# A change to a kernel

A Trainium2 kernel in Tile. Each change is traced through the code before it is run; then its result is given, and at the end why.

## The inputs

From the reference program:

~~~python
D_MODEL = 2048
BATCH = 1
SEQ = 512
DEPTH = 1
CHUNK = 64
Q_BLOCK = 128
HEAD_DIM = 128
N_HEADS_DIFF = D_MODEL // (2 * HEAD_DIM)
DIFF_QK_DIM = HEAD_DIM // 2
N_HEADS_SB = D_MODEL // (2 * HEAD_DIM)
DIFF_WIDTH = N_HEADS_DIFF * HEAD_DIM
SB_WIDTH = N_HEADS_SB * HEAD_DIM
MIX_WIDTH = DIFF_WIDTH + SB_WIDTH
IN_COLS = 3 * DIFF_WIDTH + 3 * SB_WIDTH
N_MEM = 256
N_HEADS_MEM = 4
MEM_HEAD_DIM = D_MODEL // N_HEADS_MEM
D_FF = ((8 * D_MODEL // 3 + 255) // 256) * 256
N_BUCKETS = 32
MAX_DISTANCE = 128
EPS = 1e-6
kernel_name = "hybrid_diff_stickbreak_chunk_encoder"
_drawn_inputs = setup_inputs
def setup_inputs(seed: int = 0) -> dict:
    key = jax.random.key(seed)
    ks = jax.random.split(key, 24)
    f32 = jnp.float32
    def w(k, shape, fan_in):
        return jax.random.normal(k, shape, f32) * (fan_in ** -0.5)
    def gain(k, shape):
        return 1.0 + 0.05 * jax.random.normal(k, shape, f32)
    return {
        "x": jax.random.normal(ks[0], (BATCH, SEQ, D_MODEL), f32),
        "mem": jax.random.normal(ks[1], (BATCH, N_MEM, D_MODEL), f32),
        "w_in": w(ks[2], (DEPTH, D_MODEL, IN_COLS), D_MODEL),
        "w_out": w(ks[3], (DEPTH, MIX_WIDTH, D_MODEL), MIX_WIDTH),
        "rel_bias": 0.5 * jax.random.normal(ks[4], (N_BUCKETS, N_HEADS_DIFF), f32),
        "lambda_q1": 0.1 * jax.random.normal(ks[5], (DEPTH, DIFF_QK_DIM), f32),
        "lambda_k1": 0.1 * jax.random.normal(ks[6], (DEPTH, DIFF_QK_DIM), f32),
        "lambda_q2": 0.1 * jax.random.normal(ks[7], (DEPTH, DIFF_QK_DIM), f32),
        "lambda_k2": 0.1 * jax.random.normal(ks[8], (DEPTH, DIFF_QK_DIM), f32),
        "diff_sub_gain": gain(ks[9], (DEPTH, HEAD_DIM)),
        "sb_gain": gain(ks[10], (DEPTH, HEAD_DIM)),
        "g_mix_pre": gain(ks[11], (DEPTH, D_MODEL)),
        "g_mix_post": gain(ks[12], (DEPTH, D_MODEL)),
        "w_mq": w(ks[13], (DEPTH, D_MODEL, D_MODEL), D_MODEL),
        "w_mkv": w(ks[14], (DEPTH, D_MODEL, 2 * D_MODEL), D_MODEL),
        "w_mo": w(ks[15], (DEPTH, D_MODEL, D_MODEL), D_MODEL),
        "g_mem_kv": gain(ks[16], (DEPTH, D_MODEL)),
        "g_mem_pre": gain(ks[17], (DEPTH, D_MODEL)),
        "g_mem_post": gain(ks[18], (DEPTH, D_MODEL)),
        "w_gate_up": w(ks[19], (DEPTH, D_MODEL, 2 * D_FF), D_MODEL),
        "w_down": w(ks[20], (DEPTH, D_FF, D_MODEL), D_FF),
        "g_ffn_pre": gain(ks[21], (DEPTH, D_MODEL)),
        "g_ffn_post": gain(ks[22], (DEPTH, D_MODEL)),
    }
def setup_inputs(seed=0):
    import zlib
    import numpy as np
    out = dict(_drawn_inputs(seed))
    spreads = {}
    factors = {'lambda_q1': 8.0, 'lambda_k2': 2.843}
    for name, (base, spread) in spreads.items():
        noise = np.random.default_rng([zlib.crc32(name.encode()), seed]).standard_normal(out[name].shape)
        drawn = base * np.exp(spread * noise) if base else spread * noise
        out[name] = __import__('jax').numpy.asarray(drawn.astype(out[name].dtype))
    for name, factor in factors.items():
        out[name] = (out[name] * factor).astype(out[name].dtype)
    return out
~~~

## The kernel

This version passes the check below. Parts that the changes do not touch are left out, as marked.

~~~python
import math
from collections import deque
from contextlib import ExitStack
import numpy as np
import concourse.bass as bass
import concourse.tile as tile
from concourse import mybir
from concourse._compat import with_exitstack
F32 = mybir.dt.float32
F32R = mybir.dt.float32r
BF16 = mybir.dt.bfloat16
AF = mybir.ActivationFunctionType
ALU = mybir.AluOpType
AX = mybir.AxisListType
PSUM = bass.MemoryType.PSUM
DRAM = bass.MemoryType.DRAM
P = 128
D = 2048
S = 512
M = 256
KT = D // P
NT = S // P
NCB = D // 512
HD = 8
# ... lines 25 to 29 left out
LAM_INIT = 0.8 - 0.6 * math.exp(-0.3 * 0)
# ... lines 31 to 34 left out
NE = 3
TW = 640
NR = 5
NW = 8
ORDER = (1, 2, 5, 3, 6, 7, 4)
ORDER_DN = (1, 5, 6, 3, 7, 2, 4)
ORDER_END = (1, 5, 2, 6, 3, 7, 4)
MAKE = {1: ("load", (0, 0)), 2: ("load", (1, 0)), 3: ("load", (1, 1)), 5: ("add", 1, (0, 1)),
        6: ("add", 5, (1, 1)), 7: ("add", 3, (0, 1)), 4: ("add", 6, (1, 0))}
END_CB = (3, 3, 2, 2)
END_WAIT = 0.0
# ... lines 46 to 51 stand in the diff
SY, SZ, SL = 9, 4, 11.0
TI = 0.5
CH = 8.0, 2.0
XN, MN = 4, 2
G_MIX, G_KV, G_DIFF, G_SB, G_MEM, G_FFN, G_ALL = 0, 16, 32, 33, 34, 50, 66
GP_MIX, GP_MEM, GP_FFN = range(3)
class Weights:
    def __init__(self, nc, raw, parts, chunks):
        self.nc, self.parts, self.chunks = nc, parts, chunks
        self.free = deque((raw[:, i], len(chunks)) for i in range(NR))
        self.raw, self.held, self.ready = {}, {}, {}
        self.n = self.loaded = self.nsplit = 0
        self.adds, self.sums, self.kept, self.ahead = {}, {}, set(), {}
        for n, (_, how, *x) in enumerate(chunks):
            if how == "add":
                self.adds[x[0]] = n
            elif how == "sum" and x[1] > n:
                self.ahead[x[2]] = n
                if x[2] != x[0]:
                    self.kept.add(x[0])
            elif how == "sum":
                self.kept.add(x[0])
                self.sums[x[1]] = n
    def more(self, tiles, mark, until=None):
        for t in tiles:
            self.nc.vector.tensor_copy(t[:, 0:1], mark[:, 0:1])
            self.free.append((t, len(self.chunks) if until is None else until))
    def load(self, last):
# ... lines 80 to 92 left out
    def split(self, n):
        if n < len(self.chunks):
# ... lines 95 to 101 left out
            if n in self.sums:
                m = self.sums[n]
                t, _ = self.raw[m] = self.held.pop(self.chunks[m][2])
# ... lines 105 to 135 left out
class Side:
    def __init__(self):
        self.q = deque()
        self.wait, self.time = 0, 0.0
    def add(self, gen):
        self.q.append(gen)
    def force(self):
        try:
            w = next(self.q[0]) or 0
            self.wait, self.time = (0, w) if isinstance(w, float) else (w, 0.0)
        except StopIteration:
            self.q.popleft()
    def step(self, us):
        self.time = max(0.0, self.time - us)
        if self.wait:
            self.wait -= 1
        elif self.time == 0 and self.q:
            n = len(self.q)
            self.force()
            if len(self.q) < n and self.q:
                self.force()
    def drain(self):
        while self.q:
            self.force()
        self.wait, self.time = 0, 0.0
# ... lines 161 to 164 left out
def encoder_kernel(ctx: ExitStack, tc: tile.TileContext, a: dict, out: bass.AP):
    nc = tc.nc
    wpool = ctx.enter_context(tc.tile_pool(name="wpool", bufs=1))
    bigp = ctx.enter_context(tc.tile_pool(name="bigp", bufs=1))
    cpool = ctx.enter_context(tc.tile_pool(name="cpool", bufs=1))
# ... lines 170 to 173 left out
    dram = ctx.enter_context(tc.tile_pool(name="dram", bufs=1, space=DRAM))
    cnt = [0]
    def nm(s):
        cnt[0] += 1
        return f"{s}_{cnt[0]}"
    def u(dt=F32, s="u"):
        return upool.tile([P, 512], dt, tag="u", name=nm(s))
    def fu(s):
# ... lines 182 to 188 stand in the diff
        return small[:, used[0] - n : used[0]]
    def st(n=1):
        return const(n)
    def ps():
        return pspool.tile([P, 512], F32, tag="ps", name=nm("ps"))
    def mm(o, l, r, start, stop):
        nc.tensor.matmul(o, l, r, start=start, stop=stop, skip_group_check=True)
    def split(h, l, src, pin=lambda ins: ins):
        pin(nc.scalar.copy(h, src))
        pin(nc.vector.tensor_tensor(l, src, h.bitcast(F32), op=ALU.subtract))
    pin = tc.keep_in_program_order
    def split_scaled(h, l, src, scale):
        nc.scalar.activation(h, src, AF.Copy, scale=scale)
        nc.vector.scalar_tensor_tensor(
            l, src, scale, h.bitcast(F32), op0=ALU.mult, op1=ALU.subtract
        )
    dma = nc.sync.dma_start
    chunks = []
    def ws(name, cts):
        for ct in cts:
            for half in range(2):
                chunks.append(((name, ct, half), "load", a[name][ct, half]))
    def wm(name, cb, cs):
        for c in cs:
            chunks.append(((name, cb, c), "load", a[name][cb, c]))
    def wf(name, cbs, c0, n, order, make, again=False):
        def block(c, kh, nh):
            return a[name][cbs[nh], c0 + halves(n)[kh][c]]
        for i in order:
            how, *x = make[i]
            for c in range(n):
                key = (name, cbs, c0 + c)
                if how == "load":
                    x_ = tuple(block(c, *b) for b in x)
                elif how == "add":
                    x_ = (at[*key, x[0]], block(c, *x[1]))
                    if again and i == 5:
                        x_ = (block(c, 0, 0), x_[1])
                else:
                    later_ = lambda p: len(chunks) + (order.index(p) - order.index(i)) * n
                    x_ = tuple(at[*key, p] if (*key, p) in at else later_(p) for p in x)
                    x_ += (at[*key, order[order.index(i) - 1]],)
                at[*key, i] = len(chunks)
                chunks.append(((*key, i), "load" if again and i == 5 else how, *x_))
# ... lines 233 to 241 left out
    col_pairs = [(0, 1), (2, 3)]
    dn_c0 = [2 * sum(DOWN[:b]) for b in range(len(DOWN))]
    ws("w_mk", range(KT))
    ws("w_mv", range(KT))
    for cbs in col_pairs:
        wf("w_v", cbs, 0, 4, ORDER, MAKE)
    n_v = len(chunks)
# ... lines 249 to 257 stand in the diff
        wm("w_mo", cb, range(8))
    for cbs in gu_cbs[:NE]:
        wf("w_gu", cbs, 0, 4, ORDER[:2], MAKE)
    for j, cbs in enumerate(gu_cbs):
        wf("w_gu", cbs, 0, 4, ORDER[2 if j < NE else 0 :], MAKE, 0 < j < NE)
    for b, n in enumerate(DOWN):
        for cbs in col_pairs:
            if (b, cbs) == (len(DOWN) - 1, col_pairs[-1]):
                wf("w_dn", cbs, dn_c0[b], n, ORDER_END, MAKE_END)
            else:
                wf("w_dn", cbs, dn_c0[b], n, ORDER_DN, MAKE_DN)
# ... lines 269 to 289 stand in the diff
    nlam = const(1)
    gdiff = const(1)
    junk = cpool.tile([P, 512], F32, name="junk")
    rbm = const(M)
    big = bigp.tile([P, 2, KT, S], F32R, name="big")
    dma(gains, a["gains"])
    W.load(0)
    memraw, memhl = {}, {}
    for k2 in range(8):
        memraw[k2] = u(s="memraw")
        dma(memraw[k2], a["memT"][k2])
        if k2 in (3, 7):
            W.load(1 if k2 == 3 else 2)
    trif = u(s="trif")
    tab = cpool.tile([32, HD], F32, name="tab")
# ... lines 305 to 307 left out
    def split_mem(kt):
        raw = memraw[kt // 2].rearrange("p (a b) -> p a b", a=2)[:, kt % 2]
        t = u2(s="memhl")
        split_scaled(t[:, 0], t[:, 1], raw, gains[:, G_KV + kt : G_KV + kt + 1])
# ... lines 312 to 317 left out
    for kt in range(8):
# ... lines 319 to 321 left out
    for kt in range(8, 16):
        split_mem(kt)
    def pow_rstd(dst, ss, n):
        t = st(n)
        nc.vector.tensor_scalar(t, ss, 1.0 / D, EPS, op0=ALU.mult, op1=ALU.add)
        nc.gpsimd.tensor_tensor(dst, t, mhalf[:, 0:n], op=ALU.pow)
# ... lines 328 to 340 left out
    def setup_mem():
        dma(ident, a["ident"])
        ss = st(8)
# ... lines 344 to 359 left out
    def in_form(i, k2, src, pin=lambda ins: ins):
        if i in HOMES_IN or i == 0:
            a_, b_ = HOMES_IN.get(i, HOMES_IN[5])
            k = 8 * a_ + 2 * k2
            h, l = (big[:, x, k : k + 2, b_ * M : (b_ + 1) * M] for x in range(2))
        else:
            h, l = u2(s="inh"), u2(s="inl")
        split(h, l, src, pin)
        infs[i, k2] = (h, l)
    def sub2(o, x, y):
        return nc.vector.tensor_tensor(o, x, y, op=ALU.subtract)
    def setup_gen():
# ... lines 372 to 375 left out
        nc.gpsimd.dma_start(lam[:, 0:256], a["lam"].partition_broadcast(P))
        yield 8
        nc.vector.tensor_copy(ident_b, ident)
        nc.vector.tensor_copy(ntri_r, trif[:, 0:P])
        nc.vector.tensor_copy(mask_b, trif[:, P : 3 * P])
        nc.vector.tensor_copy(ones_r, ones)
        nc.vector.tensor_scalar(nones_r, ones, -1.0, None, op0=ALU.mult)
        nc.vector.tensor_scalar(
            gdiff, gains[:, G_DIFF : G_DIFF + 1], 1.0 - LAM_INIT, None, op0=ALU.mult
        )
        yield 0
        ss, ss2, rs, s4 = st(8), st(8), st(4), st(4)
        xs = [u(s="xnat") for _ in range(XN)]
        for n in range(16):
            t, c = divmod(n, 4)
            x = xs[n % XN]
            dma(x, a["x"][t * P : (t + 1) * P, c * 512 : (c + 1) * 512])
            dst = (ss if t < 2 else ss2)[:, n % 8 : n % 8 + 1]
            nc.scalar.activation(junk, x, AF.Square, accum_out=dst)
            yield 1
        for i, s_ in enumerate((ss, ss2)):
            nc.vector.tensor_reduce(
                s4[:, 2 * i : 2 * i + 2],
                s_.rearrange("p (a b) -> p a b", b=4),
                axis=AX.X,
                op=ALU.add,
            )
        pow_rstd(rs, s4, 4)
        xT = {}
        def load_xT(n):
            if n < 16:
                k2, a_, th = n // 4, n // 2 % 2, n % 2
                xT[k2, a_, th] = u2(F32, "xT")
# ... lines 409 to 414 left out
        for k2 in range(4):
            for n in range(4):
                a_, th = divmod(n, 2)
# ... lines 418 to 428 left out
            a11, a21, a12, a22 = (xT.pop((k2, a_, th)) for a_ in range(2) for th in range(2))
# ... lines 430 to 450 left out
        nc.vector.tensor_tensor(pv, lv[:, :, 0], lv[:, :, 1], op=ALU.mult)
        sm, e, ex = st(2), st(2), st(2)
        nc.vector.tensor_reduce(sm, pv, axis=AX.X, op=ALU.add)
        nc.vector.memset(e, math.e)
        nc.gpsimd.tensor_tensor(ex, e, sm, op=ALU.pow)
        nc.vector.tensor_tensor(nlam, ex[:, 1:2], ex[:, 0:1], op=ALU.subtract)
        nc.vector.tensor_scalar(nlam, nlam, -LAM_INIT, None, op0=ALU.add)
        yield 0
        dma(tb_d[:, 0:512], tb0[0:HD])
        dma(tb_d[:, 512:TW], tb1[0:HD, 0:P])
        spread_bias(0)
    def spread_bias(h):
# ... lines 463 to 468 stand in the diff
        for half in range(2):
            wh, wl = W.get((name, ct, half))
            wh = wh.rearrange("p (a b) -> p a b", a=8)
            wl = wl.rearrange("p (a b) -> p a b", a=8)
            for k in range(8):
                kt = half * 8 + k
                mt = memhl[kt]
                mm(p, wh[:, k], mt, start=(kt == 0), stop=False)
                mm(p[:, 0:M], wl[:, k], mt[:, 0], start=False, stop=(kt == KT - 1))
                if k == 3:
                    fill()
            if half == 0:
                fill()
        t = u(s="memev")
        nc.scalar.copy(t[:, 0:M], p[:, M:512])
        nc.vector.tensor_tensor(t[:, 0:M], p[:, 0:M], t[:, 0:M], op=ALU.add)
        unscaled.append((t, dst))
        while rbm_done and unscaled:
            t, dst = unscaled.popleft()
            nc.vector.tensor_tensor(t[:, M:512], t[:, 0:M], rbm, op=ALU.mult)
            dma(dst, t[:, M:512])
            marks.append(t)
        fill()
    side.add(setup_mem())
    side.add(setup_gen())
    for ct in range(KT):
        mem_ticks("w_mk", ct, kT_d[ct])
    for ct in range(KT):
# ... lines 497 to 503 stand in the diff
            wh, wl = W.get((name, ct, half))
            wh = wh.rearrange("p (a b) -> p a b", a=8)
            wl = wl.rearrange("p (a b) -> p a b", a=8)
            for k in range(8):
                kt = half * 8 + k
                xh, xl = big[:, 0, kt], big[:, 1, kt]
                mm(p, wh[:, k], xh, start=(kt == 0), stop=False)
                mm(p, wh[:, k], xl, start=False, stop=False)
                mm(p, wl[:, k], xh, start=False, stop=(kt == KT - 1))
                if kt < KT - 1:
                    fill(0.68)
        return p
    def proj_hl(name, ct, scale):
        p = ws_proj(name, ct)
        h, l = u(F32R, "ph"), u(F32R, "pl")
        if scale == 1.0:
            split(h, l, p)
        else:
            split_scaled(h, l, p, scale)
        fill()
        return h, l
    def tok_ticks(name, cb, c, toks, accs, act, busy=True):
        wh, wl = W.get((name, cb, c))
        wh = wh.rearrange("p (a b) -> p a b", a=2)
        wl = wl.rearrange("p (a b) -> p a b", a=2)
        for k in range(2):
            kt = 2 * c + k
            ah, al = act(kt)
            for t in toks:
                xh, xl = ah[:, t * P : (t + 1) * P], al[:, t * P : (t + 1) * P]
                mm(accs[t], xh, wh[:, k], start=(kt == 0), stop=False)
                mm(accs[t], xh, wl[:, k], start=False, stop=False)
                mm(accs[t], xl, wh[:, k], start=False, stop=(kt == KT - 1))
                if busy and t % 2 and (kt < KT - 1 or t != toks[-1]):
                    fill()
    def from_big(kt):
        return big[:, 0, kt], big[:, 1, kt]
    v_d = dram.tile([NCB, NT, P, 512], F32, name="v_d")
    class Blocks:
        def __init__(self, name, cbs, c0, n, done, base=None, tile=fu, src=None, every=1,
                     need=None, chain=None):
            self.name, self.cbs, self.c0, self.n, self.done = name, cbs, c0, n, done
            self.base, self.tile, self.src, self.every = base, tile, src or ffn_part, every
            self.T, self.m, self.need, self.chain, self.order = {}, 0, need, chain, chain
        def product(self, i, apart=False):
# ... lines 549 to 598 left out
        def evict(self, i, t, p):
            T = self.T
# ... lines 601 to 603 left out
            elif i in (1, 5, 3) or i == 7 and ("r", t) not in T:
                T[i, t] = self.tile(f"p{i}_")
# ... lines 606 to 641 left out
        def evict_chain(self, i, t, p):
            T = self.T
# ... lines 644 to 665 left out
            else:
                j, tok, nh, op = {
# ... lines 668 to 671 left out
                if i == 3 and ("base12", t) in T:
                    b = T.pop(("base12", t))
                    later.append(lambda: add(c, c, b))
                if i == 7 and self.order[-1] == 4 and self.order[-2] == 7:
                    pin(add(T["base", t], p, T["base", t]))
                later.append(lambda: self.done(tok, nh, c))
    def in_part(i, kt, t):
        return (x[:, kt % 2, t * P : (t + 1) * P] for x in infs[i, kt // 2])
    def v_done(cbs):
        return lambda t, nh, c: dma(v_d[cbs[nh], t], c)
    past = set()
    def in_forms():
        for i in (3, 6, 7):
            for k2 in range(4):
                in_form(i, k2, left[k2][i], pin)
                yield 2.0
        while 5 not in past:
            yield 0
        for k2 in range(4):
            in_form(0, k2, left[k2][0], pin)
            yield 2.0
        left.clear()
# ... lines 694 to 701 stand in the diff
                   need=in_need)
        for i in ORDER:
            g.product(i)
            if n:
                past.add(i)
    while later:
        later.popleft()()
    side.drain()
    infs.clear()
    def load_v(g):
        vr = [u(s="vr") for _ in range(NT)]
        for t in range(NT):
            dma(vr[t], v_d[g, t])
        return vr
    def split_v(vr):
        r = []
        for x in vr:
            h, l = u(F32R, "vh"), u(F32R, "vl")
            split(h, l, x, pin)
# ... lines 721 to 724 left out
    def av(w, v, c0):
        o = ps()
        for j in (3, 2, 1, 0):
            wh, wl = w[j]
            vh, vl = v[j]
            r = slice(c0, c0 + P)
# ... lines 731 to 736 left out
    def subnorm(o, head, g):
        ob = u(s="o")
        nc.scalar.copy(ob, o)
        sq = u(s="sq")
        nc.scalar.activation(sq, ob, AF.Square)
        sh, sl = u(F32R, "sqh"), u(F32R, "sql")
        split(sh, sl, sq)
        yield 9.0
        ms = ps()
        mm(ms, ones_r, sh, True, False)
        mm(ms, ones_r, sl, False, True)
        y0 = u(s="y0")
# ... lines 749 to 763 stand in the diff
        kh, kl = k
        c0 = (h % 4) * P
        bt = u(s="bias")
        flat = bias_d[h].rearrange("p m -> (p m)")
        dma(
# ... lines 769 to 774 left out
        for i in range(NT - 1, -1, -1):
            n = P * (i + 1)
            nn = max(n, 256)
            mx, z = st(2), st(2)
            es = []
            for m in range(2):
                r = slice(64 * m, 64 * m + 64)
                s_ = ps()
                qs = slice(i * P, (i + 1) * P)
# ... lines 784 to 801 left out
            c2 = st(1)
# ... lines 803 to 830 left out
    def sb_gen(h, q, k, v):
# ... lines 832 to 851 left out
        for b in (2, 1, 0):
# ... lines 853 to 860 left out
            split(sph[b][:, 0:w], spl[b][:, 0:w], e)
        yield SY if h < KT - 1 else SL
# ... lines 863 to 865 left out
        for j in (3, 2, 1, 0):
            o = loc[j]
            for s_ in (sph, spl):
                mm(o, ntri_r, sp(s_, j), False, False)
                for j2 in range(j + 1, NT):
                    mm(o[:, Q0[j2] - Q0[j] :], nones_r, sp(s_, j2), False, False)
            if j < 3:
                w = width[j]
                e = u(s="w")[:, 0:w]
                nc.scalar.activation(e, zs[j][:, 0:w], AF.Exp)
                wh, wl = u(F32R, "wh"), u(F32R, "wl")
                split(wh[:, 0:w], wl[:, 0:w], e)
                wt[j] = (wh, wl)
                yield 0 if j else SZ
# ... lines 880 to 885 stand in the diff
            cq, ck = qk_cts(h)
            scale = 64 ** -0.5 if h < HD else 128 ** -0.5
            if h + 1 < HD:
                spread_bias(h + 1)
            q = proj_hl("w_qk", cq, scale)
            if h % 4 == 0:
                v = split_v(vr)
            elif h % 4 == 2 and g < 3:
# ... lines 894 to 903 stand in the diff
        def __init__(self, gp, src, dst, raw=None):
            self.gp, self.src, self.dst, self.raw = gp, src, dst, raw
            self.r2 = {}
            self.g, self.y, self.x, self.part = {}, {}, {}, {}
            self.mark = None
            self.ss = [st(4) for _ in range(NT)]
        def hold(self, t):
            if self.mark is not None:
                nc.vector.tensor_copy(t[:, 0:1], self.mark[:, 0:1])
        def load_g(self, cb):
            t = u(s="gpost")
            self.hold(t)
            dma(t, a["grows"][self.gp, cb * 512 : (cb + 1) * 512].partition_broadcast(P))
            self.g[cb] = t
        def load_x(self, t, room=None):
            for cb in range(NCB):
                if room is None:
                    x = u(s="xres")
                    self.hold(x)
                else:
                    a_, b_ = room
                    k = 8 * a_ + 2 * cb
                    x = big[:, t % 2, k : k + 2, b_ * M : (b_ + 1) * M].bitcast(F32)
                src = self.src[t * P : (t + 1) * P, cb * 512 : (cb + 1) * 512]
                dma(x, src if room is None else src.rearrange("p (a b) -> p a b", a=2))
                self.x[t, cb] = x
        def evict(self, t, cb, p):
            nc.scalar.activation(junk, p, AF.Square, accum_out=self.ss[t][:, cb : cb + 1])
            y = u(s="y")
            nc.vector.tensor_tensor(y, p, self.g[cb], op=ALU.mult)
            self.y[t, cb] = y
# ... lines 935 to 939 left out
        def scale(self, t):
            cb = END_CB[t]
            v, r1 = st(), st()
# ... lines 943 to 948 left out
        def finish_dma(self, t, cb):
# ... lines 950 to 952 left out
            nc.gpsimd.dma_start(y, self.src[r], accum_op=ALU.add)
            dma(self.dst[r], y)
        def finish(self, t, cb):
            y = self.y[t, cb]
            yy = y.rearrange("p (a b) -> p a b", a=2)
            pin(nc.vector.scalar_tensor_tensor(
                yy, yy, self.r2[t], self.x.pop((t, cb)), op0=ALU.mult, op1=ALU.add
            ))
            nc.scalar.dma_start(self.dst[t * P : (t + 1) * P, cb * 512 : (cb + 1) * 512], y)
        def residual(self, t, steps=False):
            s1, r1 = st(), st()
            nc.vector.tensor_reduce(s1, self.ss[t], axis=AX.X, op=ALU.add)
            pow_rstd(r1, s1, 1)
            ss2 = st(4)
            for cb in range(NCB):
                if cb == 2 and steps:
                    yield 2.0
                y, x = self.y[t, cb], self.x.pop((t, cb))
                nc.vector.scalar_tensor_tensor(y, y, r1, x, op0=ALU.mult, op1=ALU.add)
                nc.scalar.activation(junk, y, AF.Square, accum_out=ss2[:, cb : cb + 1])
                dma(self.dst[t * P : (t + 1) * P, cb * 512 : (cb + 1) * 512], y)
            return ss2
        def turn(self, t, cb):
            h = self.y.pop((t, cb))
            tp = ps()
            for k in range(4):
                nc.tensor.transpose(
                    tp[:, k * P : (k + 1) * P], h[:, k * P : (k + 1) * P], ident
                )
            r = slice(t * P, (t + 1) * P)
            if self.raw is not None:
                h = self.raw[cb, t] = u(s="h3")
                gain = gains[:, G_FFN + 4 * cb : G_FFN + 4 * cb + 4]
                nc.vector.tensor_tensor(
# ... lines 987 to 989 left out
                    op=ALU.mult,
                )
                return
            split(
                big[:, 0, 4 * cb : 4 * cb + 4, r],
# ... lines 995 to 1001 stand in the diff
                self.turn(t, cb)
                if cb == NCB - 1:
                    s2, r2 = st(), st()
                    nc.vector.tensor_reduce(s2, ss2, axis=AX.X, op=ALU.add)
                    pow_rstd(r2, s2, 1)
                    self.r2[t] = r2
                yield CH[1]
        def need(self, t):
            while t not in self.r2:
                for s in (side, side2):
                    if s.q:
                        s.force()
# ... lines 1014 to 1063 stand in the diff
    def fold_keys(pair, r):
        wh, wl = W.get(("w_mq", pair, r))
        wh = wh.rearrange("p (a b) -> p a b", a=8)
        wl = wl.rearrange("p (a b) -> p a b", a=8)
        p = ps()
        for k in range(8):
            o = p[:, (k // 4) * M : (k // 4 + 1) * M]
            kk = khl[8 * pair + k]
            mm(o, wh[:, k], kk[:, 0], k == 0, False)
            mm(o, wh[:, k], kk[:, 1], False, False)
            mm(o, wl[:, k], kk[:, 0], False, k == 7)
            if k % 2 and k < 7:
                fill(0.72)
# ... lines 1077 to 1079 left out
        fill(0.72)
    pT = {}
    def softmax_tok(p, es, t, scale):
        pv = p.rearrange("p (a b) -> p a b", a=2)
        nmx, z, rz = st(2), st(2), st(2)
        nc.vector.tensor_reduce(nmx, pv, axis=AX.X, op=ALU.max, negate=True)
        nc.vector.tensor_scalar(nmx, nmx, scale, None, op0=ALU.mult)
        e = u2(F32, "ce")
        for i in range(2):
            nc.scalar.activation(
                e[:, i], pv[:, i], AF.Exp, bias=nmx[:, i : i + 1], scale=scale,
                accum_out=z[:, i : i + 1],
            )
        nc.vector.reciprocal(rz, z)
        for i in range(2):
            nc.vector.tensor_scalar(e[:, i], e[:, i], rz[:, i : i + 1], None, op0=ALU.mult)
        es[t] = e
    def turn_probs(pair, es):
        yield 3
        for k in range(4):
            tp = ps()
            for t in range(NT):
                nc.tensor.transpose(
                    tp[:, t * P : (t + 1) * P],
                    es[t][:, k // 2, (k % 2) * P : (k % 2 + 1) * P],
                    ident,
                )
            ph, pl = u(F32R, "pTh"), u(F32R, "pTl")
            split(ph, pl, tp)
# ... lines 1109 to 1138 stand in the diff
            p = ps()
            for r in range(KT):
                xh, xl = (x[:, t * P : (t + 1) * P] for x in from_big(r))
                gh, gl = G[r]
                mm(p, xh, gh, r == 0, False)
                mm(p, xh, gl, False, False)
                mm(p, xl, gh, False, r == KT - 1)
                if r % 2 and r < KT - 1:
                    fill()
            softmax_tok(p, es, t, sub.r2[t])
# ... lines 1149 to 1155 stand in the diff
    def fv_lo(cb):
        return 0 if cb == NCB - 1 else M
    def fold_values(cb):
        lo = fv_lo(cb)
        for h in range(HM):
            p = [ps(), ps()]
            for c in (2 * h, 2 * h + 1):
                wh, wl = W.get(("w_mo", cb, c))
                wh = wh.rearrange("p (a b) -> p a b", a=2)
                wl = wl.rearrange("p (a b) -> p a b", a=2)
                for k in range(2):
                    kt = 2 * c + k
                    for m in range(2):
                        vh, vl = (x[:, m * P : (m + 1) * P] for x in vhl[kt])
                        s0, s1 = kt == 4 * h, kt == 4 * h + 3
                        mm(p[m], vh, wh[:, k], s0, False)
                        mm(p[m], vh, wl[:, k], False, False)
                        mm(p[m], vl, wh[:, k], False, s1)
# ... lines 1174 to 1185 left out
    def home(i, g, t, x):
        if i in HOMES:
            a_, b_ = HOMES[i]
# ... lines 1189 to 1196 left out
    def form(i, g, t, src, nk=4, pin=lambda ins: ins):
# ... lines 1198 to 1206 left out
    def late_forms(t):
        for g in range(2):
            a11, a12, a21, a22 = (h3[g + 2 * c, t + 2 * r] for r in range(2) for c in range(2))
# ... lines 1210 to 1237 left out
    for cb in range(NCB):
        sub.load_g(cb)
        fold_values(cb)
        if cb == 0:
            side.drain()
            side2.drain()
        if cb < NCB - 2:
            accs = {t: ps() for t in range(NT)}
# ... lines 1246 to 1251 left out
    for toks, cbs in (((0,), last), ((1,), last), ((2, 3), last[:1]), ((2, 3), last[1:])):
        if cbs[0] == last[0]:
            sub.load_x(toks[0])
        for cb in cbs:
            accs = {t: ps() for t in toks}
# ... lines 1257 to 1262 left out
        if cbs[-1] == last[1]:
            if toks[0] == 2:
                more = [
                    wpool.tile([P, 1024], F32, tag=f"raw{i}", name=f"raw{i}")
# ... lines 1267 to 1287 left out
    def gated(j):
        def done(t, nh, c):
            gu[j, t, nh] = c
            if (j, t, 1 - nh) not in gu:
                return
            g, f = gu.pop((j, t, 0)), gu.pop((j, t, 1))
            nc.scalar.activation(g, g, AF.Silu, scale=sub3.r2[t])
            nc.vector.scalar_tensor_tensor(f, f, sub3.r2[t], g, op0=ALU.mult, op1=ALU.mult)
            side.add(turn_act(j, t, f))
        return done
    version = {}
    def block_forms(b, past):
        n = DOWN[b]
        groups = [(g, t) for g in range((n + 1) // 2) for t in range(2)]
        def piece(g, t, th, kh):
            q = apool.tile([P, 512], F32, tag="aq", name=nm("aq"), bufs=NQ)
            todo = halves(n)[kh][2 * g : 2 * g + 2]
            j, half = divmod(dn_c0[b] + todo[0], 2)
            src = actT_d[j, 2 * th + t]
# ... lines 1307 to 1312 left out
        def sub(g, o, x, y, op=ALU.subtract):
# ... lines 1314 to 1319 left out
        s1 = {}
# ... lines 1321 to 1339 left out
        def load(k):
# ... lines 1341 to 1344 left out
        for k, (need, (g, t), _, f, gap) in enumerate(steps):
# ... lines 1346 to 1353 left out
    early = [Blocks("w_gu", cbs, 0, 4, gated(j)) for j, cbs in enumerate(gu_cbs[:NE])]
# ... lines 1355 to 1360 left out
    side.drain()
    side2.drain()
    for j, cbs in enumerate(gu_cbs):
# ... lines 1364 to 1370 left out
    side.drain()
    sub = Sub(GP_FFN, x3_d, out)
    def part(b, cbs):
        def done(t, nh, c):
            cb = cbs[nh]
            sub.mark = c
            if b == 0:
                dma(y_d[t, cb], c)
            elif b < len(DOWN) - 1:
                nc.gpsimd.dma_start(y_d[t, cb], c, accum_op=ALU.add)
            else:
                nc.scalar.activation(junk, c, AF.Square, accum_out=sub.ss[t][:, cb : cb + 1])
                ends = cb == END_CB[t]
                y = sub.y[t, cb] = fl("y") if t > 1 and ends else c
                if t == NT - 1 and ends:
                    side.drain()
                    sub.finish(2, 0)
                    sub.finish(2, 1)
                pin(nc.vector.tensor_tensor(y, c, sub.g[cb], op=ALU.mult))
                if ends and t < 2:
                    side.add(finish(t))
                elif ends:
                    sub.scale(t)
                    if t == NT - 1:
                        for x in ((2, 3), (2, 2), (3, 0), (3, 1), (3, 3), (3, 2)):
                            sub.finish(*x)
                elif cb in col_pairs[-1]:
                    sub.sum_up(t, (0, 1, cb))
# ... lines 1399 to 1409 left out
        for cbs in col_pairs:
# ... lines 1411 to 1449 left out
def layout(i):
# ... lines 1451 to 1459 left out
    return {
# ... lines 1461 to 1484 left out
        "grows": np.concatenate(
            [g[n] for n in ("g_mix_post", "g_mem_post", "g_ffn_post")],
            axis=0,
# ... lines 1488 to 1509 left out
~~~

## The check

Each version is built for the chip and then run in the instruction-level simulator with its race detector on. The run must end, and the outputs must be finite and agree with the reference within bounds. A version can fail by a data race, a semaphore race, a deadlock, NaN or inf, wrong values, a read of memory that it has not written, or a refusal by the build. The simulator fills memory that was never written with NaN and refuses most reads of bytes that still belong to an earlier tile. Tile gives a tile its slot at its first write; tiles of one tag take their slots in the order in which the code first writes them, while other ready work may be reordered; a deadlock over slots is found when the kernel is built. The race detector takes semaphore waits and drains, with what follows from them, as order. Queue order serves between TensorE's matmuls and transposes, except in the row-tile case below; on another engine it does not order a compute instruction's write after an earlier compute instruction's read, whatever the distance. It also counts as data races, when nothing orders them, two engines on one PSUM bank and 32-partition quadrant, reads included; two matmuls from different row tiles of one tiling mode into one bank and quadrant; and two Pool instructions in which different Q7 cores both read or both write the same 16 partitions, the cores being counted from each operand's start partition. A wait on an engine's compute instruction covers its earlier compute instructions. Most reads of SBUF or PSUM bytes last written under another tensor's name are refused, padding included.

## Change 1, to the kernel above

~~~diff
--- before.py
+++ after.py
@@ -46,6 +46,11 @@
 MAKE_DN = {**MAKE, 6: ("sum", 5, 3), 4: ("sum", 6, 2)}
 MAKE_END = {**MAKE, 6: ("sum", 5, 3)}
 HOMES = {1: (0, 1), 2: (1, 1), 5: (0, 0), 6: (1, 0)}
+EARLY, ORDER_MIX = (1, 7), (2, 3, 5, 6, 4)
+MAKE_MIX = {1: ("load", (0, 0)), 7: ("load", (1, 1), (0, 1)), 2: ("load", (1, 0)),
+            3: ("load", (1, 1)), 5: ("load", (0, 0), (0, 1)), 6: ("sum", 3, 5),
+            4: ("add", 6, (1, 0))}
+HOMES_MIX = {1: (0, 0), 7: (0, 1), 2: (1, 0), 5: (1, 1), 3: (0, 0), 6: (0, 1)}
 HOMES_IN = {1: (0, 0), 2: (1, 0), 5: (0, 1), 4: (1, 1)}
 DOWN = (4, 4, 3)
 YI, YS, YT = 4, (4, 2, 2, 2), (2, 2, 2)
@@ -182,7 +187,7 @@
         return upool.tile([P, 512], F32, tag="fu", name=nm(s), bufs=NF)
     def u2(dt=F32R, s="u"):
         return upool.tile([P, 2, 256], dt, tag="u", name=nm(s))
-    small = cpool.tile([P, 1280], F32, name="small")
+    small = cpool.tile([P, 1152], F32, name="small")
     used = [0]
     def const(n):
         used[0] += n
@@ -249,9 +254,12 @@
     for g in range(4):
         for h in range(4 * g, 4 * g + 4):
             ws("w_qk", qk_cts(h))
-    for cb in range(NCB):
-        wm("w_out", cb, range(8))
-    wm("w_out", NCB - 1, range(8))
+    for i in EARLY:
+        for cbs in col_pairs:
+            wf("w_out", cbs, 0, 4, (i,), MAKE_MIX)
+    for cbs in col_pairs:
+        wf("w_out", cbs, 0, 4, ORDER_MIX, MAKE_MIX)
+    n_mix = len(chunks)
     for pair in range(2):
         wm("w_mq", pair, range(KT))
     for cb in range(NCB):
@@ -269,21 +277,21 @@
     raws = wpool.tile([P, NR, 1024], F32, name="raws")
     parts = wpool.tile([P, 2, 3, 1024], F32R, name="parts")
     W = Weights(nc, raws, parts, chunks)
-    side, side2 = Side(), Side()
+    side, side2, side3 = Side(), Side(), Side()
     later = deque()
     def fill(us=1.36):
         if later:
             later.popleft()()
         side.step(us)
         side2.step(us)
+        side3.step(us)
     nc.scalar.preload_act_table_set("natural_log_exp_and_others")
     gains = const(G_ALL)
     ident = const(P)
-    ntri_r = cpool.tile([P, P], F32R, name="ntri_r")
+    consts_r = u(F32R, "consts_r")
+    ntri_r, ones_r, nones_r = (consts_r[:, i * P : (i + 1) * P] for i in range(3))
     ident_b = cpool.tile([P, P], BF16, name="ident_b")
     mask_b = cpool.tile([P, 2 * P], BF16, name="mask_b")
-    ones_r = cpool.tile([P, P], F32R, name="ones_r")
-    nones_r = cpool.tile([P, P], F32R, name="nones_r")
     ones = const(P)
     eps = const(1)
     mhalf = const(4)
@@ -463,6 +471,20 @@
         dma(bias_d[h], tb_d[h].partition_broadcast(P))
     kT_d = dram.tile([KT, P, M], F32, name="kT_d")
     vT_d = dram.tile([KT // 2, P, 2, M], F32, name="vT_d")
+    khl_d = dram.tile([KT, P, 2, M], F32R, name="khl_d")
+    vhl_d = dram.tile([KT, P, 2, M], F32R, name="vhl_d")
+    def split_memory():
+        for src, dst in ((kT_d, khl_d), (vT_d, vhl_d)):
+            for k2 in range(KT // 2):
+                r = u2(F32, "mraw")
+                dma(r, src[2 * k2 : 2 * k2 + 2].rearrange("k p m -> p k m") if src is kT_d
+                    else src[k2])
+                yield 6.0
+                for k in range(2):
+                    o = u2(s="mhl")
+                    split(o[:, 0], o[:, 1], r[:, k])
+                    dma(dst[2 * k2 + k], o)
+                    yield 6.0
     unscaled, rbm_done, marks = deque(), [], []
     def mem_ticks(name, ct, dst):
         p = ps()
@@ -497,7 +519,7 @@
         mem_ticks("w_mv", ct, vT_d[ct // 2, :, ct % 2])
     side.drain()
     memhl.clear()
-    mixT, mixhl = {}, {}
+    mix, mixed = {}, set()
     def ws_proj(name, ct):
         p = ps()
         for half in range(2):
@@ -694,8 +716,8 @@
     def in_need(i, c):
         while (i, c) not in infs:
             side.force()
-    in_raw = [wpool.tile([P, 1024], F32, tag=f"iraw{i}", name=f"iraw{i}") for i in range(NR, NW)]
-    W.more(in_raw, marks[-3], n_v)
+    in_raw = wpool.tile([P, NW - NR, 1024], F32, name="in_raw")
+    W.more([in_raw[:, i] for i in range(NW - NR)], marks[-3], n_v)
     side.add(in_forms())
     for n, cbs in enumerate(col_pairs):
         g = Blocks("w_v", cbs, 0, 4, v_done(cbs), tile=lambda s: u(s=s), src=in_part,
@@ -749,15 +771,18 @@
         nc.scalar.activation(y0, ms, AF.Ln, bias=eps, scale=1.0 / P)
         nc.scalar.activation(y0, y0, AF.Exp, scale=-0.5)
         t = u(s="nt")
-        nc.vector.scalar_tensor_tensor(t, y0, -0.5 / P, y0, op0=ALU.mult, op1=ALU.mult)
+        nc.scalar.activation(t, y0, AF.Square, scale=(0.5 / P) ** 0.5)
+        nc.vector.scalar_tensor_tensor(y0, ob, g, y0, op0=ALU.mult, op1=ALU.mult)
         nc.vector.scalar_tensor_tensor(t, ms, P * EPS, t, op0=ALU.add, op1=ALU.mult)
-        nc.vector.scalar_tensor_tensor(t, t, 1.5, y0, op0=ALU.add, op1=ALU.mult)
-        m = u(s="mixT")
-        nc.vector.scalar_tensor_tensor(m, ob, g, t, op0=ALU.mult, op1=ALU.mult)
-        mixT[head] = m
-        if head == 0:
-            mixhl[0] = (u(F32R, "mixh"), u(F32R, "mixl"))
-            split(*mixhl[0], mixT.pop(0))
+        for th in range(2):
+            if (head // 2, th) not in mix:
+                mix[head // 2, th] = u2(F32, "mix")
+            r = slice(th * M, (th + 1) * M)
+            nc.vector.scalar_tensor_tensor(
+                mix[head // 2, th][:, head % 2], t[:, r], 1.5, y0[:, r],
+                op0=ALU.subtract, op1=ALU.mult,
+            )
+        mixed.add(head)
         yield 0
     def diff_gen(h, q, k, v):
         qh, ql = q
@@ -880,6 +905,23 @@
         w = [tuple(sp([t[i] for t in wt], j) for i in range(2)) for j in range(NT)]
         o = yield from av(w, v, c0)
         yield from subnorm(o, h, gains[:, G_SB : G_SB + 1])
+    mixforms = {}
+    def mix_form(i, k2, src, loose=False):
+        if i in HOMES_MIX and not loose:
+            a_, b_ = HOMES_MIX[i]
+            k = 8 * a_ + 2 * k2
+            h, l = (big[:, x, k : k + 2, b_ * M : (b_ + 1) * M] for x in range(2))
+        else:
+            h, l = u2(s="mixh"), u2(s="mixl")
+        split(h, l, src, pin)
+        mixforms[i, k2] = (h, l)
+    def first_forms():
+        for k2 in range(4):
+            while not mixed.issuperset((2 * k2, 2 * k2 + 1)):
+                yield 0
+            mix_form(1, k2, mix[k2, 0], True)
+            yield 12.0
+    side3.add(split_memory())
     vr = load_v(0)
     for g in range(4):
         for h in range(4 * g, 4 * g + 4):
@@ -894,10 +936,8 @@
                 vr = load_v(g + 1)
             k = proj_hl("w_qk", ck, 1.0)
             (side, side2)[h % 2].add(timed((diff_gen if h < HD else sb_gen)(h, q, k, v)))
-    def split_mix(kt):
-        m = mixT.pop(kt)
-        split(big[:, 0, kt], big[:, 1, kt], m)
-        mixhl[kt] = from_big(kt)
+            if h == 13:
+                side3.add(first_forms())
     x2_d = dram.tile([S, D], F32, name="x2_d")
     x3_d = dram.tile([S, D], F32, name="x3_d")
     class Sub:
@@ -995,7 +1035,8 @@
                 big[:, 1, 4 * cb : 4 * cb + 4, r],
                 tp.rearrange("p (a b) -> p a b", a=4),
             )
-        def chain(self, t):
+        def chain(self, t, wait=0.0):
+            yield wait
             ss2 = yield from self.residual(t, True)
             yield CH[0]
             for cb in range(NCB):
@@ -1014,50 +1055,82 @@
     sub = Sub(GP_MIX, a["x"], x2_d)
     khl = {}
     def load_keys(pair):
+        for k in range(8 * pair, 8 * pair + 8):
+            khl[k] = u2(s="khl")
+            dma(khl[k], khl_d[k])
+            yield 2
+    def mix_forms():
         for k2 in range(4):
-            kr = u2(F32, "kraw")
-            dma(kr, kT_d[8 * pair + 2 * k2 : 8 * pair + 2 * k2 + 2].rearrange("k p m -> p k m"))
-            yield 4
-            kk = [u2(s="khl") for _ in range(2)]
-            for k in range(2):
-                split(kk[k][:, 0], kk[k][:, 1], kr[:, k])
-                khl[8 * pair + 2 * k2 + k] = kk[k]
+            t = u2(F32, "s7")
+            pin(sub2(t, mix[k2, 1], mix[k2, 0]))
+            mix_form(7, k2, t)
             yield 2
-    for cb in range(NCB - 1):
-        sub.load_g(cb)
-        accs = [ps() for _ in range(NT)]
-        for c in range(8):
-            if cb == 0:
-                while 2 * c + 1 not in mixT:
-                    for s in (side, side2):
-                        if s.q:
-                            s.force()
-                for kt in (2 * c, 2 * c + 1):
-                    if kt in mixT:
-                        split_mix(kt)
-            tok_ticks("w_out", cb, c, range(NT), accs, mixhl.__getitem__)
-        for t in range(NT):
-            sub.evict(t, cb, accs[t])
-        fill()
-        if cb == 1:
-            side.add(load_keys(0))
-    cb = NCB - 1
-    sub.load_g(cb)
-    sub.load_x(0)
-    sub.load_x(1)
-    for half in range(2):
-        toks = (2 * half, 2 * half + 1)
-        accs = {t: ps() for t in toks}
-        for c in range(8):
-            if half and c == 4:
+        for k2 in range(4):
+            while not mixed.issuperset((8 + 2 * k2, 9 + 2 * k2)):
+                yield 0
+            a11, a12, a21, a22 = (mix.pop((k2 + 4 * c, r)) for r in range(2) for c in range(2))
+            mix_form(2, k2, a12)
+            pin(sub2(a21, a21, a22))
+            yield 1
+            pin(sub2(a11, a11, a21))
+            yield 1
+            pin(sub2(a12, a12, a11))
+            late_mix[k2] = (a11, a22)
+            yield 1
+            while (1, 1) not in done_mix:
+                yield 0
+            mix_form(3, k2, a12)
+            yield 1
+            mix_form(5, k2, a21)
+            yield 1
+        for n, i in enumerate((6, 4)):
+            for k2 in range(4):
+                while (7, 1) not in done_mix:
+                    yield 0
+                mix_form(i, k2, late_mix[k2][n])
+                yield 2.0
+    late_mix, done_mix = {}, set()
+    def mix_part(i, kt, t):
+        return (x[:, kt % 2, t * P : (t + 1) * P] for x in mixforms[i, kt // 2])
+    def mix_done(cbs):
+        def done(t, nh, c):
+            cb = cbs[nh]
+            sub.mark = c
+            nc.scalar.activation(junk, c, AF.Square, accum_out=sub.ss[t][:, cb : cb + 1])
+            nc.vector.tensor_tensor(c, c, sub.g[cb], op=ALU.mult)
+            sub.y[t, cb] = c
+            if cb == col_pairs[-1][t < 2]:
+                (side, side2)[t // 2].add(sub.chain(t, 12.0 * (t > 1)))
+        return done
+    def mix_need(i, c):
+        while (i, c) not in mixforms:
+            for s in (side, side2, side3) if len(mixed) < KT else (side3,):
+                if s.q:
+                    s.force()
+    side3.add(mix_forms())
+    pairs = [Blocks("w_out", cbs, 0, 4, mix_done(cbs), tile=lambda s: u(s=s), src=mix_part, every=2,
+                    need=mix_need) for cbs in col_pairs]
+    for i in EARLY:
+        for n, g in enumerate(pairs):
+            g.product(i)
+            done_mix.add((i, n))
+    mix_raw = wpool.tile([P, NW - NR, 1024], F32, name="mix_raw")
+    W.more([mix_raw[:, i] for i in range(NW - NR)], pairs[1].T[7, 1], n_mix)
+    for n, g in enumerate(pairs):
+        g.every = 1
+        for cb in g.cbs:
+            sub.load_g(cb)
+        for i in ORDER_MIX:
+            if n and i == 5:
+                sub.load_x(0)
+                sub.load_x(1)
+                side.add(load_keys(0))
+            if n and i == 4:
                 sub.load_x(2)
-            tok_ticks("w_out", cb, c, toks, accs, mixhl.__getitem__)
-        for t in toks:
-            sub.evict(t, cb, accs[t])
-        for t in toks:
-            (side, side2)[half].add(sub.chain(t))
+            g.product(i)
+    while later:
+        later.popleft()()
     sub.load_x(3)
-    mixhl.clear()
     G = {}
     gmem = st(KT)
     nc.vector.tensor_scalar(gmem, gains[:, G_MEM : G_MEM + KT], 512 ** -0.5, None, op0=ALU.mult)
@@ -1109,30 +1182,24 @@
             pT[4 * pair + k] = (ph, pl)
             yield 1
     vhl = {}
-    def load_values(c2s, early):
-        for c2 in c2s:
-            vr = u2(F32, "vraw")
-            dma(vr, vT_d[c2])
+    def load_values(cts, early):
+        for ct in cts:
+            if early:
+                vv = u2(s="vhl")
+                vhl[ct] = (vv[:, 0], vv[:, 1])
+            else:
+                vv = big[:, :, ct, 0:M]
+                vhl[ct] = (big[:, 0, ct, 0:M], big[:, 1, ct, 0:M])
+            dma(vv, vhl_d[ct])
             if early:
                 yield 3
-            for i in range(2):
-                ct = 2 * c2 + i
-                if early:
-                    vv = u2(s="vhl")
-                    h, l = vv[:, 0], vv[:, 1]
-                else:
-                    h, l = big[:, 0, ct, 0:M], big[:, 1, ct, 0:M]
-                split(h, l, vr[:, i])
-                vhl[ct] = (h, l)
-            if early:
-                yield 0
     for pair in range(2):
         for r in range(KT):
             fold_keys(pair, r)
         if pair == 0:
             side.add(load_keys(1))
         else:
-            side2.add(load_values([0], True))
+            side2.add(load_values([0, 1], True))
         es = {}
         for t in range(NT):
             sub.need(t)
@@ -1149,7 +1216,7 @@
             fill()
         G.clear()
         side.add(turn_probs(pair, es))
-    for _ in load_values(range(1, 8), False):
+    for _ in load_values(range(2, KT), False):
         pass
     h3 = {}
     sub = Sub(GP_MEM, x2_d, x3_d, h3)
~~~

### Trace

1. The diff, hunk by hunk.
 - Constants: `EARLY`, `ORDER_MIX`, `MAKE_MIX`, `HOMES_MIX`.
 - `small` shrinks from 1280 to 1152 columns.
 - The `w_out` chunk list goes from `wm` to `wf` blocks, and `n_mix` is new.
 - `side3` is added. `ntri_r`, `ones_r` and `nones_r` become slices of one `u` tile.
 - `khl_d` and `vhl_d` in DRAM are filled by `split_memory`.
 - `in_raw` becomes one tile of three rows.
 - `subnorm` has new arithmetic and writes `mix[head // 2, th]`.
 - `mix_form`, `first_forms` and `mix_forms` build operands, partly in `big`.
 - The `w_out` product now runs through `Blocks`, with `mix_done` as the output hook; `mix_raw` is new.
 - `load_keys` and `load_values` read the stored splits.

2. `small`. Printed constants: gains 66, ident 128, ones 128, rbm 256 and about 7 more, near 585. The sum is near 990, with some left-out statistics on top. 1152 leaves about 160 columns, so no overflow shows.

3. SBUF space. `mix_raw` is a new name in `wpool`: 3 × 4 KiB = 12 KiB per partition. `in_raw` has the bytes of the three old `iraw` tiles. Savings are 512 B in `small` and 1536 B in the three constants, so growth is about 10 KiB if names do not share. The number of `u` slots is left out, so the total cannot be formed. This remains a risk without a line to support it.

4. `consts_r`. Is each slice written before it is read? `setup_gen` writes `ntri_r` from `trif`, `ones_r` from `ones`, and `nones_r` from `ones` times -1. `side.drain()` after the `w_mv` loop finishes that generator before any head runs. Offsets are 0, 128 and 256 of 512 columns; columns 384 to 511 are never read. The slot stays taken up to the last head, as a live tile should.

5. Stored memory splits. `split_memory` for k2=0 reads `kT_d[0:2]`, splits each k into `o[:, 0]` and `o[:, 1]`, and stores `khl_d[0]` and `khl_d[1]`. The last trip, k2=7 of values, stores `vhl_d[14]` and `vhl_d[15]`. `vT_d[k2]` is [P, 2, M], matching `r`. Is it finished before `load_keys(0)` is traced? `side3` is a FIFO holding `split_memory`, `first_forms`, `mix_forms`. Product 1 calls `mix_need`, which forces `side3` until form (1, k2) exists, and that form lies behind `split_memory`. Both stores are therefore traced first.

6. Head coverage of `mix`. Head 0 creates (0,0) and (0,1) and fills index 0 of each; head 1 fills index 1. Head 15 fills (7, th) index 1. `mixed.add(head)` follows both writes; `first_forms` and the second loop of `mix_forms` test `issuperset` for the pair, and the form 7 loop comes behind `first_forms` in `side3`. No unwritten half is read.

7. Waits in the side queues. `first_forms` yields until heads 0 to 7 are mixed. `mix_need` forces `side`, `side2` and `side3` while `len(mixed) < KT`, so the heads advance. For form 2 the test concerns heads 8 to 15, likewise forced. Form 3 waits for `(1, 1) in done_mix`, and form 6 for `(7, 1)`; both are added in the EARLY loop, before ORDER_MIX asks for them. Forms 1, 7 and 2 lie before those waits for k2=0 only: form 2 at k2=1 sits behind form 3 at k2=0, but by then `(1, 1)` is set. No Python loop is left spinning.

8. Homes in `big`. Form 1 is loose (`u` tiles). Form 7 is at (0,1), 2 at (1,0), 5 at (1,1), 3 at (0,0), and 6 reuses (0,1) after product 7 of both column pairs. Form 4 is in `u` tiles. Could `turn` overwrite a form too early? For tokens 0 and 1 of the last pair, the chain starts at column block 3, and `turn` writes columns 0 to 255. Forms 2 and 3 are finished for that pair by then, while form 6 uses columns 256 to 511. Chains of tokens 2 and 3 start at column block 2. Its exact eviction point is left out; a finish at product 4 would follow the last home read.

9. Weights and signs in `Blocks`. `MAKE_MIX` gives 5 = B11+B12, 7 = B22+B12, 6 = B22+B11+B12, 4 = 6+B21, the same combinations as `MAKE`, if `add` and a two-part load add. The forms are 1: A11, 7: A21-A11, 2: A12, 5: A21-A22, 6: A11-A21+A22, 3: A12 minus form 6, 4: A22. Expanding p6+p5+p3-p1 gives A11·B12+A12·B22, and p1+p2 gives C11. The scheme is thus consistent with positive weights and positive activations, and is linear in `mix`: negated activations negate the product.

10. `subnorm`, now by value. Before: `t` = -0.5/P·y0², times (ms + P·EPS), about -0.5; then (`t` + 1.5)·y0, about +y0; so `mixT` = +ob·g·y0. After: `nc.scalar.activation(t, y0, AF.Square, scale=(0.5 / P) ** 0.5)` makes t = +0.5/P·y0². Multiplied by (ms + P·EPS) it is about +0.5. `y0` becomes ob·g·y0. Then `t[:, r], 1.5, y0[:, r], op0=ALU.subtract, op1=ALU.mult` gives (0.5 - 1.5)·ob·g·y0 = -ob·g·y0. Could the operand order be 1.5 - t? `split_scaled` takes `src`, `scale`, `h` as src·scale - h, so the operator's left side is the first tensor; op0 reads t - 1.5. Every `mix` element of all 16 heads has its sign flipped.

11. Is the flip undone? The old path multiplied `w_out` directly with `+mixT` in `tok_ticks`, and `evict` applied `g` unchanged; that version passed, and the diff alters neither the gains nor the host layout. `mix_done` squares `c` (sign lost) and multiplies by `sub.g[cb]`, positive as before. `residual` computes y·r1 + x with a positive r1. `mix_form` copies the sign, and `mix_forms` only takes differences, which are odd in `mix`. The body of `Blocks.evict` is left out, but the same class feeds `v_d` directly through `v_done` and `Silu` with scale `r2` in `gated`, so the printed uses want a plain positive product. Nothing printed restores the sign.

12. Effect. x2 becomes x - g·norm(mix@w_out) instead of x + that. The branch is normalised, so both terms have unit order and the error is as large as the signal. All values stay finite.

13. Remaining accesses. In `load_values` with `early` false, `vv = big[:, :, ct, 0:M]` has shape [P, 2, M], matching `vhl_d[ct]`. The DMA into `big` follows the last `from_big` reads in program order, which Tile tracks. Operands of `sub2` in `mix_forms` and of the new ScalarE `Square` are SBUF fp32, and `ms` remains the only PSUM input of its instruction.

14. Weighing. No race, deadlock or unwritten read is established. The growth of about 10 KiB is possible trouble only. The sign change in `subnorm` holds on every schedule and reaches the output through the first residual. The forecast is a completed run with finite outputs far from the reference.

Verdict before the run: it gives wrong values (chance of passing: 17 in 100).

### Result

The version was refused by the build.

~~~text
ValueError: only gpsimd can initiate dmas that cast (dtypes that differ, or float32r to float32r), but attempted to cast in_=AP(tensor=Tile(name='mhl_204_2862', shape=VecI64([128, 2, 256]), dtype=dt.float32r, base_partition=0, manual_sbuf_range=None, manual_base_name=None, donated_from=None), offset=0, ap=[[512, 128], [256, 2], [1, 256]], const_val=None, runtime_checks=(), dep_tracking_offset=None) to out=AP(tensor=Tile(name='khl_d_175', shape=VecI64([16, 128, 2, 256]), dtype=dt.float32r, base_partition=0, manual_sbuf_range=None, manual_base_name=None, donated_from=None), offset=0, ap=[[512, 128], [256, 2], [1, 256]], const_val=None, runtime_checks=(), dep_tracking_offset=None)
  line 287, in fill: side3.step(us)
  line 159, in step: self.force()
  line 149, in force: w = next(self.q[0]) or 0
  line 486, in split_memory: dma(dst[2 * k2 + k], o)
~~~

## Trying a fix

The message says that only gpsimd may issue a casting DMA, and it counts float32r to float32r as a cast. Its source, `mhl_204_2862`, is `o`; its destination is `khl_d_175`. Both are float32r, and `dma` is `nc.sync.dma_start`. The new store in `split_memory` is traced first. The new loads from `khl_d` and `vhl_d` into float32r tiles and `big` have the same slip. A repair must store bytes between float32 views and leave float32r loads to gpsimd. Float32 DRAM tiles do this; gpsimd loads also keep a float32r producer for the matmuls, which a bitcast destination would not. Step 10 found a separate fault: every `mix` element is negated. `mix_done` can restore the sign in its gain multiply, keeping the ScalarE `Square`.

~~~diff
--- before.py
+++ after.py
@@ -472,6 +472,6 @@
     kT_d = dram.tile([KT, P, M], F32, name="kT_d")
     vT_d = dram.tile([KT // 2, P, 2, M], F32, name="vT_d")
-    khl_d = dram.tile([KT, P, 2, M], F32R, name="khl_d")
-    vhl_d = dram.tile([KT, P, 2, M], F32R, name="vhl_d")
+    khl_d = dram.tile([KT, P, 2, M], F32, name="khl_d")
+    vhl_d = dram.tile([KT, P, 2, M], F32, name="vhl_d")
     def split_memory():
         for src, dst in ((kT_d, khl_d), (vT_d, vhl_d)):
@@ -484,5 +484,5 @@
                     o = u2(s="mhl")
                     split(o[:, 0], o[:, 1], r[:, k])
-                    dma(dst[2 * k2 + k], o)
+                    dma(dst[2 * k2 + k], o.bitcast(F32))
                     yield 6.0
     unscaled, rbm_done, marks = deque(), [], []
@@ -1058,5 +1058,5 @@
         for k in range(8 * pair, 8 * pair + 8):
             khl[k] = u2(s="khl")
-            dma(khl[k], khl_d[k])
+            nc.gpsimd.dma_start(khl[k], khl_d[k])
             yield 2
     def mix_forms():
@@ -1098,5 +1098,7 @@
             sub.mark = c
             nc.scalar.activation(junk, c, AF.Square, accum_out=sub.ss[t][:, cb : cb + 1])
-            nc.vector.tensor_tensor(c, c, sub.g[cb], op=ALU.mult)
+            nc.vector.scalar_tensor_tensor(
+                c, c, -1.0, sub.g[cb], op0=ALU.mult, op1=ALU.mult
+            )
             sub.y[t, cb] = c
             if cb == col_pairs[-1][t < 2]:
@@ -1191,5 +1193,5 @@
                 vv = big[:, :, ct, 0:M]
                 vhl[ct] = (big[:, 0, ct, 0:M], big[:, 1, ct, 0:M])
-            dma(vv, vhl_d[ct])
+            nc.gpsimd.dma_start(vv, vhl_d[ct])
             if early:
                 yield 3
~~~

The stores now join float32 to float32 on sync, and both loads cast on gpsimd, which the message permits. Rounding a stored float32r value again should leave it unchanged. The negative factor turns the first branch positive before the residual, unless a left-out line already does so. No tile grows. The refusal came during tracing, so it could hide a shortage of SBUF for `mix_raw` or a slot deadlock; these remain the main risks, with a pass somewhat more likely than not. Chance of passing: 62 in 100.

The patched version passed the check.

The run confirms the two mends together; it was not on a chip. The patch cures the refusal and keeps the stored splits and the ScalarE `Square`, but moves both loads off the sync queue. "A repair must store bytes between float32 views" is too strong: the rule also allows a `float32r` store that gpsimd issues. For the loads, a sync DMA into a `.bitcast(F32)` view casts nothing, as `load_x` with a `room` shows for `big`. That data is then read as float32, though, so `load_x` does not show that matmuls would take operands loaded so. Negating the gains given to `subnorm` would also restore the sign. No run tested either hunk alone.

## Why change 1 failed

The rule comes from the Trainium skill's page on DMA: only a DMA issued from GpSimd may cast, and a `float32r` destination always counts as a cast, even from a `float32r` source. Matching shapes do not matter to it.

Before the change, the sync loads of this data went from `F32` `kT_d` and `vT_d` into `F32` tiles, and `split` ran afterwards on compute engines.

The sign has its own rule: a factor negated once in a linear path has to be negated again before the residual is added, unless the residual subtracts the branch instead.

On a chip. The build refuses this version, so no program exists and nothing reaches a chip.

The trace in hindsight. Step 5 missed the fault. It followed `split_memory` and the store into `khl_d` for indices and trace order only, and never compared dtypes or the issuing queue. Step 13 repeated this: "has shape [P, 2, M], matching `vhl_d[ct]`" took matching shapes for a legal transfer. The printed `u2` default and the declaration of `khl_d`, read with the cast row of the DMA page, show the refusal before any run.

Step 7 erred on a side point: "Forms 1, 7 and 2 lie before those waits for k2=0 only" holds for form 2 alone. All four parts of form 1 are made in `first_forms`, and all four of form 7 in the first loop of `mix_forms`, before any wait on `done_mix`.

Step 14 then forecast a completed run, although a build refusal comes before any value.

The sign flip of step 10 follows from the printed code. The patched version undoes it in `mix_done`. That the flip alone would fail the check was not run.

To carry over. When a change stores `float32r` tiles to DRAM or loads them back, check the dtype at both ends of each new DMA and which engine issues it: two dtypes that differ, or a `float32r` destination whatever the source, count as a cast, which only GpSimd may issue.
